# A change to a kernel

A Trainium2 kernel in Tile for eight cores. Each change is traced through the code before it is run; then its result is given, and at the end why.

## The inputs

From the reference program:

~~~python
D_MODEL = 1024
BATCH = 1
SEQ = 1024
DEPTH = 1
HEAD_DIM = 64
GRID_W = 64
NA_HEADS = 8
NA_KH_MAX = 8
NA_KW = 16
NA_QCB = NA_KW
NA_SPAN = 2 * NA_KW
SW_HEADS = 8
SW_KV_HEADS = 2
SW_WINDOW = 128
SW_BLOCK = 128
T5_BUCKETS = 32
T5_MAX_DIST = 128
FFN_HIDDEN = -(-8 * D_MODEL // (3 * 256)) * 256
A_W = NA_HEADS * HEAD_DIM
B_QW = SW_HEADS * HEAD_DIM
B_KVW = SW_KV_HEADS * HEAD_DIM
IN_WIDTHS = [A_W, A_W, A_W, B_QW, B_KVW, B_KVW, D_MODEL, D_MODEL]
IN_WIDTH = sum(IN_WIDTHS)
IN_SPLITS = list(np.cumsum(IN_WIDTHS)[:-1])
RMS_EPS = 1e-6
NEG_INF = -1e30
kernel_name = "hybrid_natten_swa_gated_encoder_block"
_drawn_inputs = setup_float32
def setup_float32(seed: int = 0) -> dict:
    key = jax.random.key(0)
    ks = jax.random.split(key, 18)
    f32 = jnp.float32
    def w(k, shape, fan_in):
        return jax.random.normal(k, shape, f32) * fan_in ** -0.5
    def gain(k, shape):
        return 1.0 + 0.05 * jax.random.normal(k, shape, f32)
    return {
        "x": jax.random.normal(ks[0], (BATCH, SEQ, D_MODEL), f32),
        "norm_mix": gain(ks[1], (DEPTH, D_MODEL)),
        "w_in": w(ks[2], (DEPTH, D_MODEL, IN_WIDTH), D_MODEL),
        "q_norm_a": gain(ks[3], (DEPTH, HEAD_DIM)),
        "k_norm_a": gain(ks[4], (DEPTH, HEAD_DIM)),
        "rpb_a": 0.1 * jax.random.normal(ks[5], (DEPTH, 2 * NA_KH_MAX - 1, 2 * NA_KW - 1, NA_HEADS), f32),
        "q_norm_b": gain(ks[6], (DEPTH, HEAD_DIM)),
        "k_norm_b": gain(ks[7], (DEPTH, HEAD_DIM)),
        "sink_b": 1.0 + 0.5 * jax.random.normal(ks[8], (DEPTH, SW_HEADS), f32),
        "t5_table": 0.1 * jax.random.normal(ks[9], (T5_BUCKETS, SW_HEADS), f32),
        "w_branch_a": w(ks[10], (DEPTH, A_W, D_MODEL), A_W),
        "w_branch_b": w(ks[11], (DEPTH, B_QW, D_MODEL), B_QW),
        "w_out": w(ks[12], (DEPTH, D_MODEL, D_MODEL), D_MODEL),
        "norm_ffn": gain(ks[13], (DEPTH, D_MODEL)),
        "w_gate": w(ks[14], (DEPTH, D_MODEL, FFN_HIDDEN), D_MODEL),
        "w_up": w(ks[15], (DEPTH, D_MODEL, FFN_HIDDEN), D_MODEL),
        "w_down": w(ks[16], (DEPTH, FFN_HIDDEN, D_MODEL), FFN_HIDDEN),
    }
def setup_float32(seed=0):
    import zlib
    import numpy as np
    out = dict(_drawn_inputs(seed))
    spreads = {}
    factors = {'norm_mix': 5.489,
     'q_norm_a': 8.0,
     'k_norm_a': 8.0,
     'rpb_a': 6.878,
     'q_norm_b': 8.0,
     'k_norm_b': 8.0,
     'sink_b': 8.0,
     't5_table': 8.0,
     'norm_ffn': 6.508}
    for name, (base, spread) in spreads.items():
        noise = np.random.default_rng([zlib.crc32(name.encode()), seed]).standard_normal(out[name].shape)
        drawn = base * np.exp(spread * noise) if base else spread * noise
        out[name] = __import__('jax').numpy.asarray(drawn.astype(out[name].dtype))
    for name, factor in factors.items():
        out[name] = (out[name] * factor).astype(out[name].dtype)
    return out
def setup_inputs():
    return {k: jnp.asarray(v).astype(jnp.bfloat16) for k, v in setup_float32(0).items()}
~~~

## The kernel

This version passes the check below.

~~~python
import numpy as np
import ml_dtypes
import concourse.bass as bass
from concourse import mybir
BF = mybir.dt.bfloat16
F16 = mybir.dt.float16
F32 = mybir.dt.float32
AF = mybir.ActivationFunctionType
ALU = mybir.AluOpType
AX = mybir.AxisListType
ALL = ("core_a", "core_b", "hbm")
GROUPS = [list(range(8))]
NEG = -1e30
EPS = 1e-6
SPAN = [0, 8, 24, 32]
TYPE = [0, 1, 1, 2]
NRING = 24
HOLD = 5
def input_shard_spec():
    return {
        "x": (None, ALL, None),
        "rpb_a": (None, None, None, ALL),
        "sink_b": (None, ALL),
        "t5_table": (None, ALL),
    }
def _t5_onehot():
    rel = np.arange(-128, 129)
    half, max_exact = 16, 8
    ret = (rel > 0).astype(np.int32) * half
    n = np.abs(rel)
    large = max_exact + (np.log(np.maximum(n, 1) / max_exact) / np.log(128 / max_exact) * (half - max_exact)).astype(np.int32)
    large = np.minimum(large, half - 1)
    bucket = ret + np.where(n < max_exact, n, large)
    oh = np.zeros((33, 512), np.float32)
    oh[32] = NEG
    for i, b in enumerate(bucket):
        oh[b, 127 + i] = 1.0
        oh[32, 127 + i] = 0.0
    return oh.astype(ml_dtypes.bfloat16)
def kernel(tc, ins, outs):
    nc = tc.nc
    ET = mybir.EngineType
    pid = nc.partition_id()
    out = outs[0][0]
    x = ins["x"][0]
    w_in = ins["w_in"][0]
    c_onehot = nc.inline_tensor(_t5_onehot(), name="c_onehot")
    c_neg = nc.inline_tensor(np.full((16, 3 * 15 * 32), NEG, np.float32).astype(ml_dtypes.bfloat16), name="c_neg")
    c_ident = nc.inline_tensor(np.eye(128, dtype=np.float16), name="c_ident")
    sel_np = np.zeros((2, 64, 4, 2, 32), np.float32)
    for j in range(4):
        for r in range(2):
            for c in range(32):
                sel_np[r, SPAN[j] + c, j, r, c] = 1.0
    cb_np = np.concatenate([np.eye(128), np.eye(128)[::-1], sel_np.reshape(128, 256)], axis=1)
    c_b = nc.inline_tensor(cb_np.astype(ml_dtypes.bfloat16), name="c_b")
    rskew = nc.dram_tensor("rskew", [3, 16, 15, 32], BF)
    tbrow = nc.dram_tensor("tbrow", [1, 512], BF)
    with tc.sbuf_pool(name="const", bufs=1) as cp, \
         tc.sbuf_pool(name="work", bufs=2) as wp, \
         tc.sbuf_pool(name="ring", bufs=1) as rp, \
         tc.psum_pool(name="ps", bufs=1) as pp, \
         tc.manual_schedule(engines={ET.PE, ET.Activation, ET.DVE, ET.Pool, ET.SP}):
        def ps(tag, shape=(128, 512), dt=F32):
            return pp.tile(list(shape), dt, tag=tag, bufs=2, name="ps_" + tag)
        def f32t():
            return wp.tile([128, 512], F32, tag="f4", bufs=4, name="f4")
        nc.scalar.preload_act_table_set("natural_log_exp_and_others")
        nc.scalar.dma_start(out=rskew.ap().rearrange("a b c d -> (a b c d)").rearrange("(p f) -> p f", p=16), in_=c_neg[:, :])
        x_own = cp.tile([128, 1024], BF, name="x_own")
        nc.sync.dma_start(out=x_own[:], in_=x)
        wv = w_in.rearrange("(k p) c -> p k c", p=128)
        kv = pid // 4
        wq = [cp.tile([128, 8, 128], BF, name=f"wq{i}") for i in range(3)]
        for i, offs in enumerate(((pid * 64, pid * 64 + 1536), (pid * 64 + 512, kv * 64 + 2048), (kv * 64 + 2176, pid * 64 + 1024))):
            if i == 2:
                rt = ins["rpb_a"][0, 0:1, 0:1, 0:1]
                def src(off, ap):
                    return bass.AP(tensor=rt.tensor, offset=rt.offset + off, ap=ap)
                def dst(off, ap):
                    return bass.AP(tensor=rskew.ap().tensor, offset=off, ap=ap)
                TS = 16 * 480
                nc.sync.dma_start(out=dst(TS, [[481, 16], [32, 15], [1, 16]]), in_=src(7, [[0, 16], [31, 15], [1, 16]]))
                nc.sync.dma_start(out=dst(8 * 480, [[481, 8], [32, 15], [1, 16]]), in_=src(7, [[0, 8], [31, 15], [1, 16]]))
                nc.sync.dma_start(out=dst(2 * TS + 8, [[481, 9], [32, 15], [1, 16]]), in_=src(7, [[0, 9], [31, 15], [1, 16]]))
                nc.sync.dma_start(out=dst(0, [[32, 15], [480, 8], [1, 16]]), in_=src(15, [[31, 15], [-1, 8], [1, 16]]))
                nc.sync.dma_start(out=dst(2 * TS + 9 * 480 + 16, [[32, 15], [480, 7], [1, 16]]), in_=src(6, [[31, 15], [-1, 7], [1, 16]]))
            for h, off in enumerate(offs):
                nc.sync.dma_start(out=wq[i][:, :, h * 64:(h + 1) * 64], in_=wv[:, :, bass.ds(off, 64)])
        ident = cp.tile([128, 128], F16, name="ident")
        nc.scalar.dma_start(out=ident[:], in_=c_ident[:, :])
        g_rows = cp.tile([16, 128], BF, name="g_rows")
        nc.scalar.dma_start(out=g_rows[0:8], in_=ins["norm_mix"][0].rearrange("(k p) -> k p", p=128))
        nc.scalar.dma_start(out=g_rows[8:16], in_=ins["norm_ffn"][0].rearrange("(k p) -> k p", p=128))
        cb = cp.tile([128, 512], BF, name="cb")
        identb, flip, sel = cb[:, 0:128], cb[:, 128:256], cb[:, 256:512].rearrange("p (j c) -> p j c", j=4)
        onehot = cp.tile([33, 512], BF, name="onehot")
        t5 = cp.tile([33, 1], BF, name="t5")
        nc.scalar.dma_start(out=onehot[:], in_=c_onehot[:, :])
        gains = cp.tile([128, 2], BF, name="gains")
        sink = cp.tile([128, 1], BF, name="sink")
        hTo = [cp.tile([128, 2, 128], F16, name=f"hTo{h}") for h in range(4)]
        hT = [cp.tile([128, 8, 2, 128], F16, tag=f"big{h}", name=f"hT{h}") for h in range(4)]
        wgi = rp.tile([128, 8, 256], BF, tag="ring", bufs=NRING, name="wgi")
        with tc.collective(replica_groups=GROUPS, shared_outs=[h[:] for h in hT], sems=4) as cc:
            nc.gpsimd.dma_start(out=t5[0:32], in_=ins["t5_table"][:, :])
            warm = cp.tile([128, 512], BF, name="warm")
            nc.vector.memset(warm[:], 0.0)
            eps1 = cp.tile([128, 1], F32, name="eps1")
            nc.vector.memset(eps1[:], EPS)
            nc.vector.memset(t5[32:33], 1.0)
            blk64 = cp.tile([128, 128], BF, name="blk64")
            nc.vector.memset(blk64[:], 0.0)
            for h in range(2):
                nc.vector.memset(blk64[h * 64:(h + 1) * 64, h * 64:(h + 1) * 64], 1.0 / 64)
            ones = cp.tile([128, 128], BF, name="ones")
            nc.vector.memset(ones[:], 1.0 / 1024)
            bias_r = cp.tile([128, 2, 3, 384], BF, tag="br", name="bias_r")
            nc.vector.memset(bias_r[:], NEG)
            def warm_up(n):
                for _ in range(n):
                    w_ps = ps("s")
                    nc.tensor.matmul(w_ps[:], lhsT=warm[:, 0:128], rhs=warm[:], start=True, stop=True)
            ss = cp.tile([128, 2], F32, name="ss")
            junk = wp.tile([128, 1024], BF, tag="junk", bufs=1, name="junk")
            nc.scalar.activation(junk[:, 0:512], x_own[:, 0:512], AF.Square, accum_out=ss[:, 0:1])
            nc.vector.tensor_tensor_reduce(out=junk[:, 512:1024], in0=x_own[:, 512:1024], in1=x_own[:, 512:1024], scale=1.0, scalar=0.0,
                                           op0=ALU.mult, op1=ALU.add, accum_out=ss[:, 1:2])
            ssb = cp.tile([128, 1], F32, name="ssb")
            nc.vector.tensor_scalar(out=ssb[:], in0=ss[:, 1:2], scalar1=1.0 / 1024, scalar2=EPS, op0=ALU.mult, op1=ALU.add)
            rx = cp.tile([128, 1], F32, name="rx")
            nc.scalar.activation(rx[:], ss[:, 0:1], AF.Ln, bias=ssb[:], scale=1.0 / 1024)
            nc.scalar.activation(rx[:], rx[:], AF.Exp, scale=-0.5)
            ho = wp.tile([128, 1024], F16, tag="x", bufs=5, name="ho")
            warm_up(8)
            gt_ps = ps("tp", (128, 16), F16)
            g16 = cp.tile([16, 128], F16, name="g16")
            nc.vector.tensor_copy(g16[:], g_rows[:])
            nc.tensor.transpose(gt_ps[:], g16[:], ident[0:16, 0:16])
            gT = cp.tile([128, 16], F16, name="gT")
            nc.vector.tensor_copy(gT[:], gt_ps[:])
            g_mix, g_ffn = gT[:, 0:8], gT[:, 8:16]
            nc.vector.tensor_scalar(out=ho[:, 0:512], in0=x_own[:, 0:512], scalar1=rx[:], scalar2=None, op0=ALU.mult)
            nc.scalar.activation(ho[:, 512:1024], x_own[:, 512:1024], AF.Copy, scale=rx[:])
            sent = []
            for h in range(4):
                if h % 2 == 0:
                    tp = ps("tp", (128, 4, 128), F16)
                    for k in range(4):
                        nc.tensor.transpose(tp[:, k], ho[:, (2 * h + k) * 128:(2 * h + k + 1) * 128], ident[:])
                nc.vector.tensor_tensor(out=hTo[h][:], in0=tp[:, 2 * (h % 2):2 * (h % 2) + 2], in1=g_mix[:, 2 * h:2 * h + 2].unsqueeze(2).to_broadcast([128, 2, 128]), op=ALU.mult)
                d = hT[h][:].rearrange("p r k t -> p r (k t)")
                inc = cc.remote_dma_broadcast_einops(d, hTo[h][:].rearrange("p k t -> p (k t)"), remote_sem=cc.sems[h], repeat="R p f -> S p R f")
                sent.append((d, inc))
            tb_ps = ps("o")
            nc.tensor.matmul(tb_ps[0:1, :], lhsT=t5[:], rhs=onehot[:], start=True, stop=True)
            tb_sb = cp.tile([1, 512], BF, name="tb_sb")
            nc.scalar.copy(tb_sb[:], tb_ps[0:1, :])
            warm_up(5)
            for h, (d, inc) in enumerate(sent):
                cc.wait_inc(cc.sems[h], inc, acquire=[d])
        nc.gpsimd.dma_start(out=tbrow[:, :], in_=tb_sb[:])
        for i, (n, p0) in enumerate((("q_norm_a", 0), ("k_norm_a", 0), ("q_norm_b", 64), ("k_norm_b", 64))):
            nc.gpsimd.dma_start(out=gains[p0:p0 + 64, i % 2:i % 2 + 1], in_=ins[n][0].rearrange("(p o) -> p o", o=1))
        nc.gpsimd.dma_start(out=sink[:], in_=ins["sink_b"][0:1, 0:1].to_broadcast([128, 1]))
        nc.gpsimd.dma_start(out=cb[:], in_=c_b[:, :])
        bias_f = cp.tile([128, 384], BF, name="bias_f")
        for r in range(16):
            if r == 8:
                nc.sync.dma_start(out=wgi[:], in_=wv[:, :, bass.ds(pid * 256 + 2304, 256)])
                nc.sync.dma_start(out=bias_f[:], in_=bass.AP(tensor=tbrow.ap().tensor, offset=0, ap=[[1, 128], [1, 384]]))
            g, rs = r // 8, min(max(r - 4, 0), 8)
            c0 = (rs - 4 * g) * 32
            p0 = (r - 8 * g) * 16
            nc.sync.dma_start(out=bias_r[p0:p0 + 16, g, :, c0:c0 + 256],
                              in_=dst((rs - r + 7) * 32, [[480, 16], [TS, 3], [1, 256]]))
        bias_b = cp.tile([128, 384], BF, name="bias_b")
        gain = cp.tile([128, 1], F32, name="gain")
        nc.vector.scalar_tensor_tensor(out=gain[:], in0=gains[:, 0:1], scalar=-0.125, in1=gains[:, 1:2], op0=ALU.mult, op1=ALU.mult)
        nsink = cp.tile([128, 1], F32, name="nsink")
        nc.vector.tensor_scalar(out=nsink[:], in0=sink[:], scalar1=-1.0, scalar2=None, op0=ALU.mult)
        sb_mid = [cp.tile([128, 385], F32, name=f"sb_mid{i}") for i in range(3)]
        sb_end = [cp.tile([128, 257], F32, name=f"sb_end{i}") for i in range(2)]
        for s in sb_mid:
            nc.vector.tensor_copy(s[:, 384:385], nsink[:])
        for s in sb_end:
            nc.vector.tensor_copy(s[:, 256:257], nsink[:])
        def ring(shape, src_ap, name, hold=False):
            t_ = rp.tile(shape, BF, tag="ring", bufs=NRING, name=name)
            if hold:
                nc.vector.memset(t_[0:1, 0:1, 0:1], 0.0)
            nc.sync.dma_start(out=t_[:], in_=src_ap)
            return t_
        wab = []
        wba_v = ins["w_branch_a"][0].rearrange("(h d) n -> d h n", d=64)
        wbb_v = ins["w_branch_b"][0].rearrange("(h d) n -> d h n", d=64)
        for i in range(4):
            t_ = rp.tile([128, 2, 1024], BF, tag="ring", bufs=NRING, name="wab")
            nc.sync.dma_start(out=t_[0:64], in_=wba_v[:, 2 * i:2 * i + 2])
            nc.sync.dma_start(out=t_[64:128], in_=wbb_v[:, 2 * i:2 * i + 2])
            wab.append(t_)
        wo_v = ins["w_out"][0].rearrange("(k p) n -> p k n", p=128)
        wo = [ring([128, 2, 1024], wo_v[:, 2 * i:2 * i + 2], "wo") for i in range(4)]
        wg_v = ins["w_gate"][0].rearrange("(k p) n -> p k n", p=128)
        wu_v = ins["w_up"][0].rearrange("(k p) n -> p k n", p=128)
        wd_v = ins["w_down"][0].rearrange("(k p) n -> p k n", p=128)
        ffn_w = []
        def load_ffn(j):
            gt = ring([128, 8, 256], wg_v[:, :, j * 256:(j + 1) * 256], "gt", j == HOLD)
            ut = ring([128, 8, 256], wu_v[:, :, j * 256:(j + 1) * 256], "ut")
            ffn_w.append((gt, ut))
        for j in range(HOLD):
            load_ffn(j)
        qT = cp.tile([128, 1024], F16, name="qT")
        kT = cp.tile([128, 1024], F16, name="kT")
        qv = qT[0:64].rearrange("p (g j r c) -> p g j r c", g=2, j=4, r=8)
        kvw = kT[0:64].rearrange("p (r c) -> p r c", c=64)
        v_a = cp.tile([128, 4, 4, 64], BF, name="v_a")
        v_t = cp.tile([128, 8, 128], BF, name="v_t")
        pjs, rss, sqs = {}, {}, {}
        def mm_qk(h, i, ks=range(8)):
            if (h, i) not in pjs:
                pjs[h, i] = ps("s" if (h, i) == (1, 0) else "pj")
            for k in ks:
                nc.tensor.matmul(pjs[h, i][:], lhsT=wq[i][:, k], rhs=hT[k // 2][:, 4 * h:4 * h + 4, k % 2], start=(k == 0), stop=(k == 7))
        def sq_qk(h, i):
            sq = wp.tile([128, 512], BF, tag="sq", bufs=3, name="sq")
            nc.scalar.activation(sq[:], pjs[h, i][:], AF.Square)
            sqs[h, i] = sq
        def ms_qk(h, i):
            ms = ps("tp")
            nc.tensor.matmul(ms[:], lhsT=blk64, rhs=sqs[h, i][:], start=True, stop=True)
            ln = f32t()
            nc.scalar.activation(ln[:], ms[:], AF.Ln, bias=eps1[:])
            rs = f32t()
            nc.scalar.activation(rs[:], ln[:], AF.Exp, scale=-0.5)
            rss[h, i] = rs
        def nm_qk(h, i):
            pj, rs = pjs[h, i], rss[h, i]
            if i:
                nc.vector.scalar_tensor_tensor(out=kT[:, h * 512:(h + 1) * 512], in0=pj[:], scalar=gain[:], in1=rs[:], op0=ALU.mult, op1=ALU.mult)
            else:
                nc.vector.tensor_tensor(out=qT[64:128, h * 512:(h + 1) * 512], in0=pj[64:128], in1=rs[64:128], op=ALU.mult)
        def nm_qa(h):
            pj, rs = pjs[h, 0], rss[h, 0]
            nc.vector.tensor_tensor(out=qv[:, h], in0=pj[0:64].rearrange("p (r j c) -> p j r c", r=8, j=4),
                                    in1=rs[0:64].rearrange("p (r j c) -> p j r c", r=8, j=4), op=ALU.mult)
        pvs = {}
        def mm_v(t):
            if t % 4 == 0:
                pvs[t // 4] = ps("o", (128, 4, 128))
            for k in range(8):
                nc.tensor.matmul(pvs[t // 4][:, t % 4], lhsT=hT[k // 2][:, t, k % 2], rhs=wq[2][:, k], start=(k == 0), stop=(k == 7))
        def ev_v(t):
            (nc.vector.tensor_copy if t < 4 else nc.scalar.copy)(v_t[:, t:t + 4], pvs[t // 4][:])
        def mm_sel(G):
            pv = ps("tp")
            for g in range(G, G + 2):
                for j in range(4):
                    for r2 in range(2):
                        c = (g - G) * 256 + j * 64
                        nc.tensor.matmul(pv[r2 * 64:(r2 + 1) * 64, c:c + 64], lhsT=sel[:, j], rhs=v_t[:, 2 * g + r2, 64:128], start=True, stop=True)
            nc.scalar.copy(v_a[:, G:G + 2], pv[:].rearrange("p (g j d) -> p g j d", g=2, j=4))
        OT = cp.tile([128, 8, 128], BF, name="OT")
        OTf = OT[:].rearrange("p s t -> p (s t)")
        blk = {}
        def st_score(kind, n):
            s_ps = ps("s")
            if kind == "a":
                g, j = n // 4, n % 4
                nk = ne = 384
                nc.tensor.matmul(s_ps[:, 0:nk], lhsT=qT[0:64, n * 128:(n + 1) * 128],
                                 rhs=kvw[:, 4 * g:4 * g + nk // 32, SPAN[j]:SPAN[j] + 32], start=True, stop=True)
                s = wp.tile([128, 384], F32, tag="s", bufs=2, name="s")
                bias, init = bias_r[:, g, TYPE[j], 0:nk], 1e30
                vs = [v_a[:, g + c, j] for c in range(3)]
            else:
                lo, hi = max(0, n - 1), min(8, n + 2)
                nk = (hi - lo) * 128
                ne = nk + 1
                b0 = (lo - n + 1) * 128
                nc.tensor.matmul(s_ps[:, 0:nk], lhsT=qT[64:128, n * 128:(n + 1) * 128], rhs=kT[64:128, lo * 128:hi * 128], start=True, stop=True)
                s = sb_end[n // 7] if n in (0, 7) else sb_mid[n % 3]
                bias, init = bias_b[:, b0:b0 + nk], nsink[:]
                vs = [v_t[:, lo + c, 0:64] for c in range(hi - lo)]
            blk[kind, n] = (s_ps, s, bias, init, nk, ne, vs)
        def st_exp(kind, n):
            s_ps, s, bias, init, nk, ne, vs = blk[kind, n]
            m = wp.tile([128, 1], F32, tag="m", bufs=4, name="m")
            nc.vector.tensor_tensor_reduce(out=s[:, 0:nk], in0=s_ps[:, 0:nk], in1=bias, scale=1.0, scalar=init,
                                           op0=ALU.add, op1=ALU.min, accum_out=m[:])
            p = wp.tile([128, 385], F16, tag="p", bufs=4, name="p")
            sm = wp.tile([128, 1], F32, tag="sm", bufs=4, name="sm")
            nc.scalar.activation(p[:, 0:ne], s[:, 0:ne], AF.Exp, bias=m[:], scale=-1.0, accum_out=sm[:])
            blk[kind, n] = [p, nk, vs, sm]
        def st_rec(kind, n):
            sm = blk[kind, n][3]
            rs = wp.tile([128, 1], F32, tag="rs", bufs=4, name="rs")
            nc.vector.reciprocal(rs[:], sm[:])
            blk[kind, n][3] = rs
        def st_norm(kind, n):
            p, nk, vs, rs = blk[kind, n]
            pn = wp.tile([128, 384], F16, tag="pn", bufs=3, name="pn")
            nc.vector.tensor_scalar(out=pn[:, 0:nk], in0=p[:, 0:nk], scalar1=rs[:], scalar2=None, op0=ALU.mult)
            blk[kind, n] = [pn, nk, vs]
        tps = {}
        def st_pt(i):
            bl = steps[i]
            tp = ps("tp", (128, 6, 128), F16)
            pT = wp.tile([128, 6, 128], F16, tag="pT", bufs=2, name="pT")
            w = 0
            for kn in bl:
                pn, nk, vs = blk[kn][:3]
                blk[kn] = (pn, nk, vs, pT, w)
                for c in range(nk // 128):
                    nc.tensor.transpose(tp[:, w + c], pn[:, c * 128:(c + 1) * 128], ident[:])
                w += nk // 128
            tps[i] = (tp, pT, w)
        def st_ev(i):
            tp, pT, w = tps[i]
            if i % 2:
                nc.scalar.copy(pT[:, 0:w], tp[:, 0:w])
            else:
                nc.vector.tensor_copy(pT[:, 0:w], tp[:, 0:w])
        o_of = {}
        def st_o(i):
            for kind, n in steps[i]:
                if n % 4 == 0:
                    o_of[kind, n // 4] = ps("o")
            todo = [(c, kn) for c in range(3) for kn in steps[i]]
            if len({kind for kind, n in steps[i]}) == 1:
                todo.sort(key=lambda u: u[1])
            for c, (kind, n) in todo:
                pn, nk, vs, pT, w = blk[kind, n]
                o = o_of[kind, n // 4][0:64] if kind == "a" else o_of[kind, n // 4][64:128]
                if c < len(vs):
                    nc.tensor.matmul(o[:, (n % 4) * 128:(n % 4 + 1) * 128], lhsT=vs[c], rhs=pT[:, w + c], start=(c == 0), stop=(c == len(vs) - 1))
        def st_ot(kind, n):
            h = n // 4
            o = o_of[kind, h][0:64] if kind == "a" else o_of[kind, h][64:128]
            if n % 2:
                n0 = n % 4 - 1
                if kind == "a":
                    nc.vector.tensor_copy(OTf[0:64, h * 512:(h + 1) * 512].rearrange("p (r j c) -> p j r c", r=8, j=4)[:, n0:n0 + 2],
                                          o.rearrange("p (j r c) -> p j r c", j=4, r=8)[:, n0:n0 + 2])
                else:
                    nc.scalar.copy(OTf[64:128, (n - 1) * 128:(n + 1) * 128], o[:, n0 * 128:(n0 + 2) * 128])
        egs = [cp.tile([128, 8, 128], F16, name=f"egs{i}") for i in range(2)]
        eg = cp.tile([128, 2, 8, 128], F16, name="eg")
        gp_of = {}
        def st_gate(q):
            u, k = q // 8, q % 8
            i, h = u // 2, u % 2
            if k == 0:
                gp_of[u] = ps("pj")
            nc.tensor.matmul(gp_of[u][:], lhsT=wgi[:, k, i * 128:(i + 1) * 128], rhs=hT[k // 2][:, 4 * h:4 * h + 4, k % 2], start=(k == 0), stop=(k == 7))
        def st_tanh(u):
            i, h = u // 2, u % 2
            nc.scalar.activation(egs[i][:, 4 * h:4 * h + 4], gp_of[u][:].rearrange("p (s t) -> p s t", s=4), AF.Tanh, scale=0.5)
        def send_gate(cc, i):
            return cc.remote_dma_broadcast_einops(eg[:, i], egs[i][:], remote_sem=cc.sems[i], rearrange="R p S t -> S p R t")
        for p in range(4):
            for h, i in ((0, 0), (0, 1), (1, 0)):
                mm_qk(h, i, (2 * p, 2 * p + 1))
        steps = [[("b", 0)], [("b", 1)], [("b", 2)]] + [[("a", i), ("b", i + 3)] for i in range(5)] + [[("a", 5), ("a", 6)], [("a", 7)]]
        gq = [0]
        def gates(n):
            for _ in range(n):
                if gq[0] < 32:
                    st_gate(gq[0])
                    gq[0] += 1
                    if gq[0] % 8 == 0 and gq[0] > 8:
                        st_tanh(gq[0] // 8 - 1)
        def negate(g):
            nc.vector.tensor_scalar(out=bias_r[:, g], in0=bias_r[:, g], scalar1=-1.0, scalar2=None, op0=ALU.mult)
        def scores(n):
            for kn in steps[n] if n < len(steps) else []:
                st_score(*kn)
        def normalize(n):
            for st in (st_rec, st_norm):
                for kn in steps[n] if 0 <= n < len(steps) else []:
                    st(*kn)
        orecv = wp.tile([128, 8, 128], BF, tag="x", bufs=5, name="orecv")
        with tc.collective(replica_groups=GROUPS, shared_outs=[eg[:, 0], eg[:, 1], orecv[:]], sems=3) as cc:
            negate(0)
            sq_qk(0, 0)
            sq_qk(0, 1)
            ms_qk(0, 0)
            mm_v(0)
            ms_qk(0, 1)
            for t in range(1, 4):
                mm_v(t)
            nm_qk(0, 0)
            nm_qa(0)
            ev_v(0)
            nm_qk(0, 1)
            sq_qk(1, 0)
            mm_v(4)
            mm_v(5)
            bb_ps = ps("tp")
            nc.tensor.matmul(bb_ps[:, 0:384], lhsT=flip, rhs=bias_f[:], start=True, stop=True)
            nc.vector.tensor_scalar(out=bias_b[:], in0=bb_ps[:, 0:384], scalar1=-1.0, scalar2=None, op0=ALU.mult)
            mm_qk(1, 1, range(4))
            ms_qk(1, 0)
            scores(0)
            mm_qk(1, 1, range(4, 8))
            sq_qk(1, 1)
            st_exp(*steps[0][0])
            nm_qk(1, 0)
            nm_qa(1)
            mm_v(6)
            mm_v(7)
            ms_qk(1, 1)
            scores(1)
            st_exp(*steps[1][0])
            gates(8)
            normalize(0)
            nm_qk(1, 1)
            scores(2)
            st_exp(*steps[2][0])
            st_pt(0)
            ev_v(4)
            normalize(1)
            negate(1)
            mm_sel(0)
            st_ev(0)
            mm_sel(2)
            st_tanh(0)
            st_pt(1)
            scores(3)
            incs = {}
            for n in range(3, 12):
                for kn in steps[n] if n < len(steps) else []:
                    st_exp(*kn)
                normalize(n - 1)
                if n - 2 < len(steps):
                    st_ev(n - 2)
                scores(n + 1)
                gates(2)
                if n - 3 < len(steps):
                    st_o(n - 3)
                gates(2)
                if n - 1 < len(steps):
                    st_pt(n - 1)
                if 0 <= n - 3 < len(steps):
                    for kn in steps[n - 3]:
                        st_ot(*kn)
                for i in range(2):
                    if gq[0] >= 16 * (i + 1) and i not in incs:
                        incs[i] = send_gate(cc, i)
            st_o(9)
            st_ot(*steps[9][0])
            incs[2] = cc.remote_dma_broadcast_einops(orecv[:], OT[:], remote_sem=cc.sems[2], rearrange="R p S t -> S p R t")
            for i, d in enumerate((eg[:, 0], eg[:, 1], orecv[:])):
                cc.wait_inc(cc.sems[i], incs[i], acquire=[d])
        warm_up(5)
        nc.scalar.preload_act_table_set("natural_log_exp_and_others")
        for j in range(HOLD, 11):
            load_ffn(j)
        dn_w = []
        for hf in range(2):
            for i in range(0, 22, 4):
                n = min(4, 22 - i)
                dn_w.append(ring([128, n, 512], wd_v[:, i:i + n, hf * 512:(hf + 1) * 512], "dn"))
        yT = wp.tile([128, 8, 128], BF, tag="x", bufs=5, name="yT")
        f = lambda a: a.rearrange("p i t -> p (i t)")
        for hf in range(2):
            pa_ = ps("s", (128, 4, 128))
            pb_ = ps("pj", (128, 4, 128))
            for i in range(4):
                c = hf * 4 + (0, 2, 1, 3)[i]
                for r in range(8):
                    nc.tensor.matmul(pa_[:, i], lhsT=wab[r // 2][0:64, r % 2, c * 128:(c + 1) * 128], rhs=orecv[0:64, r], start=(r == 0), stop=(r == 7))
                    nc.tensor.matmul(pb_[:, i], lhsT=wab[r // 2][64:128, r % 2, c * 128:(c + 1) * 128], rhs=orecv[64:128, r], start=(r == 0), stop=(r == 7))
            ya, yb = f32t(), f32t()
            nc.vector.scalar_tensor_tensor(out=ya[:].rearrange("p (i t) -> p i t", i=2), in0=eg[:, :, 2 * hf:2 * hf + 2].rearrange("p i r t -> p i (r t)"), scalar=1.0, in1=pa_[:].rearrange("p (i r) t -> p i (r t)", i=2), op0=ALU.add, op1=ALU.mult)
            nc.vector.scalar_tensor_tensor(out=yb[:].rearrange("p (i t) -> p i t", i=2), in0=eg[:, :, 4 + 2 * hf:6 + 2 * hf].rearrange("p i r t -> p i (r t)"), scalar=1.0, in1=pb_[:].rearrange("p (i r) t -> p i (r t)", i=2), op0=ALU.add, op1=ALU.mult)
            nc.vector.tensor_tensor(out=f(yT[:, hf * 4:hf * 4 + 4]), in0=ya[:], in1=yb[:], op=ALU.add)
        x2 = cp.tile([128, 1024], F32, tag="br", name="x2")
        x2b = wp.tile([128, 1024], BF, tag="x", bufs=5, name="x2b")
        h2T = wp.tile([128, 8, 128], BF, tag="x", bufs=5, name="h2T")
        sqT = wp.tile([128, 8, 128], BF, tag="x", bufs=5, name="sqT")
        po = [ps("o") for _ in range(2)]
        for ks in (range(4), range(4, 8)):
            for hf in range(2):
                for k in ks:
                    nc.tensor.matmul(po[hf][:], lhsT=yT[:, k - k % 4 + (0, 2, 1, 3)[k % 4]], rhs=wo[k // 2][:, k % 2, hf * 512:(hf + 1) * 512], start=(k == 0), stop=(k == 7))
        def resid(o, hf):
            nc.vector.scalar_tensor_tensor(out=o[:, hf * 512:(hf + 1) * 512], in0=po[hf][:], scalar=0.5, in1=x_own[:, hf * 512:(hf + 1) * 512], op0=ALU.mult, op1=ALU.add)
        resid(x2b, 0)
        resid(x2b, 1)
        for hf in range(2):
            tp = ps("tp", (128, 4, 128), BF)
            for k in range(4):
                nc.tensor.transpose(tp[:, k], x2b[:, hf * 512 + k * 128:hf * 512 + (k + 1) * 128], identb)
            nc.vector.tensor_tensor(out=h2T[:, hf * 4:hf * 4 + 4], in0=tp[:], in1=g_ffn[:, hf * 4:hf * 4 + 4].unsqueeze(2).to_broadcast([128, 4, 128]), op=ALU.mult)
            nc.scalar.activation(sqT[:, hf * 4:hf * 4 + 4], tp[:], AF.Square)
        resid(x2, 0)
        resid(x2, 1)
        rB = cp.tile([128, 128], F32, name="rB")
        def row_scale():
            ms = ps("tp")
            for k in range(8):
                nc.tensor.matmul(ms[:, 0:128], lhsT=ones, rhs=sqT[:, k], start=(k == 0), stop=(k == 7))
            lnB = cp.tile([128, 128], F32, name="lnB")
            nc.scalar.activation(lnB[:], ms[:, 0:128], AF.Ln, bias=eps1[:])
            nc.scalar.activation(rB[:], lnB[:], AF.Exp, scale=-0.5)
            nc.scalar.preload_act_table(AF.Silu)
        us = cp.tile([128, 22, 128], BF, name="us")
        for j in range(11):
            pg = ps("pj" if j % 2 else "s", (128, 4, 128))
            for wi, wt in enumerate(ffn_w[j]):
                for i in range(2):
                    for k in range(8):
                        nc.tensor.matmul(pg[:, wi * 2 + i], lhsT=wt[:, k, i * 128:(i + 1) * 128], rhs=h2T[:, k], start=(k == 0), stop=(k == 7))
            if j == 0:
                row_scale()
            gu = f32t()
            g4 = gu[:].rearrange("p (i t) -> p i t", i=4)
            nc.vector.tensor_tensor(out=g4, in0=pg[:], in1=rB[:].unsqueeze(1).to_broadcast([128, 4, 128]), op=ALU.mult)
            sl = wp.tile([128, 2, 128], F32, tag="sl", bufs=2, name="sl")
            nc.scalar.activation(sl[:], g4[:, 0:2], AF.Silu)
            nc.vector.tensor_tensor(out=us[:, 2 * j:2 * j + 2], in0=g4[:, 2:4], in1=sl[:], op=ALU.mult)
        every = [cp.tile([128, 8, 256], BF, tag=f"big{i}", name="every") for i in range(4)]
        ov = out.rearrange("(r p) f -> p r f", p=128)
        with tc.collective(replica_groups=GROUPS, shared_outs=[e[:] for e in every], sems=4) as cc:
            incs = []
            for i in range(4):
                acc = ps("o" if i < 2 else "tp")
                w0, hf = i % 2 * 256, i // 2
                for k in range(22):
                    nc.tensor.matmul(acc[:, 0:256], lhsT=us[:, k], rhs=dn_w[hf * 6 + k // 4][:, k % 4, w0:w0 + 256], start=(k == 0), stop=(k == 21))
                res = cp.tile([128, 256], BF, name=f"res{i}")
                nc.vector.tensor_tensor(out=res[:], in0=acc[:, 0:256], in1=x2[:, i * 256:(i + 1) * 256], op=ALU.add)
                incs.append(cc.remote_dma_broadcast_einops(every[i][:], res[:], remote_sem=cc.sems[i], repeat="R p f -> S p R f"))
            for i in range(4):
                cc.wait_inc(cc.sems[i], incs[i], acquire=[every[i][:]])
        for i in range(4):
            nc.scalar.dma_start(out=ov[:, :, i * 256:(i + 1) * 256], in_=every[i][:])
~~~

## The check

Each version is built for the chip and then run in the instruction-level simulator with its race detector on. The run must end, and the outputs must be finite and agree with the reference within bounds. A version can fail by a data race, a semaphore race, a deadlock, NaN or inf, wrong values, a read of memory that it has not written, or a refusal by the build. The simulator fills memory that was never written with NaN and refuses most reads of bytes that still belong to an earlier tile. Tile gives a tile its slot at its first write; tiles of one tag take their slots in the order in which the code first writes them, while other ready work may be reordered; a deadlock over slots is found when the kernel is built.

## Change 1, to the kernel above

~~~diff
--- before.py
+++ after.py
@@ -15,7 +15,7 @@
 SPAN = [0, 8, 24, 32]
 TYPE = [0, 1, 1, 2]
 NRING = 24
-HOLD = 5
+HOLD = 7
 def input_shard_spec():
     return {
         "x": (None, ALL, None),
@@ -66,13 +66,14 @@
         def f32t():
             return wp.tile([128, 512], F32, tag="f4", bufs=4, name="f4")
         nc.scalar.preload_act_table_set("natural_log_exp_and_others")
-        nc.scalar.dma_start(out=rskew.ap().rearrange("a b c d -> (a b c d)").rearrange("(p f) -> p f", p=16), in_=c_neg[:, :])
         x_own = cp.tile([128, 1024], BF, name="x_own")
         nc.sync.dma_start(out=x_own[:], in_=x)
         wv = w_in.rearrange("(k p) c -> p k c", p=128)
         kv = pid // 4
         wq = [cp.tile([128, 8, 128], BF, name=f"wq{i}") for i in range(3)]
         for i, offs in enumerate(((pid * 64, pid * 64 + 1536), (pid * 64 + 512, kv * 64 + 2048), (kv * 64 + 2176, pid * 64 + 1024))):
+            for h, off in enumerate(offs):
+                nc.sync.dma_start(out=wq[i][:, :, h * 64:(h + 1) * 64], in_=wv[:, :, bass.ds(off, 64)])
             if i == 2:
                 rt = ins["rpb_a"][0, 0:1, 0:1, 0:1]
                 def src(off, ap):
@@ -85,25 +86,26 @@
                 nc.sync.dma_start(out=dst(2 * TS + 8, [[481, 9], [32, 15], [1, 16]]), in_=src(7, [[0, 9], [31, 15], [1, 16]]))
                 nc.sync.dma_start(out=dst(0, [[32, 15], [480, 8], [1, 16]]), in_=src(15, [[31, 15], [-1, 8], [1, 16]]))
                 nc.sync.dma_start(out=dst(2 * TS + 9 * 480 + 16, [[32, 15], [480, 7], [1, 16]]), in_=src(6, [[31, 15], [-1, 7], [1, 16]]))
-            for h, off in enumerate(offs):
-                nc.sync.dma_start(out=wq[i][:, :, h * 64:(h + 1) * 64], in_=wv[:, :, bass.ds(off, 64)])
+        g_rows = cp.tile([16, 128], BF, name="g_rows")
+        nc.scalar.dma_start(out=g_rows[0:8], in_=ins["norm_mix"][0].rearrange("(k p) -> k p", p=128))
         ident = cp.tile([128, 128], F16, name="ident")
         nc.scalar.dma_start(out=ident[:], in_=c_ident[:, :])
-        g_rows = cp.tile([16, 128], BF, name="g_rows")
-        nc.scalar.dma_start(out=g_rows[0:8], in_=ins["norm_mix"][0].rearrange("(k p) -> k p", p=128))
         nc.scalar.dma_start(out=g_rows[8:16], in_=ins["norm_ffn"][0].rearrange("(k p) -> k p", p=128))
         cb = cp.tile([128, 512], BF, name="cb")
         identb, flip, sel = cb[:, 0:128], cb[:, 128:256], cb[:, 256:512].rearrange("p (j c) -> p j c", j=4)
         onehot = cp.tile([33, 512], BF, name="onehot")
         t5 = cp.tile([33, 1], BF, name="t5")
-        nc.scalar.dma_start(out=onehot[:], in_=c_onehot[:, :])
         gains = cp.tile([128, 2], BF, name="gains")
         sink = cp.tile([128, 1], BF, name="sink")
         hTo = [cp.tile([128, 2, 128], F16, name=f"hTo{h}") for h in range(4)]
         hT = [cp.tile([128, 8, 2, 128], F16, tag=f"big{h}", name=f"hT{h}") for h in range(4)]
         wgi = rp.tile([128, 8, 256], BF, tag="ring", bufs=NRING, name="wgi")
         with tc.collective(replica_groups=GROUPS, shared_outs=[h[:] for h in hT], sems=4) as cc:
+            nc.gpsimd.dma_start(out=rskew.ap().rearrange("a b c d -> (a b c d)").rearrange("(p f) -> p f", p=16), in_=c_neg[:, :])
             nc.gpsimd.dma_start(out=t5[0:32], in_=ins["t5_table"][:, :])
+            nc.gpsimd.dma_start(out=onehot[:], in_=c_onehot[:, :])
+            bias_r = cp.tile([128, 2, 3, 384], BF, tag="br", name="bias_r")
+            nc.gpsimd.memset(bias_r[:], NEG)
             warm = cp.tile([128, 512], BF, name="warm")
             nc.vector.memset(warm[:], 0.0)
             eps1 = cp.tile([128, 1], F32, name="eps1")
@@ -115,8 +117,6 @@
                 nc.vector.memset(blk64[h * 64:(h + 1) * 64, h * 64:(h + 1) * 64], 1.0 / 64)
             ones = cp.tile([128, 128], BF, name="ones")
             nc.vector.memset(ones[:], 1.0 / 1024)
-            bias_r = cp.tile([128, 2, 3, 384], BF, tag="br", name="bias_r")
-            nc.vector.memset(bias_r[:], NEG)
             def warm_up(n):
                 for _ in range(n):
                     w_ps = ps("s")
@@ -132,7 +132,7 @@
             nc.scalar.activation(rx[:], ss[:, 0:1], AF.Ln, bias=ssb[:], scale=1.0 / 1024)
             nc.scalar.activation(rx[:], rx[:], AF.Exp, scale=-0.5)
             ho = wp.tile([128, 1024], F16, tag="x", bufs=5, name="ho")
-            warm_up(8)
+            warm_up(9)
             gt_ps = ps("tp", (128, 16), F16)
             g16 = cp.tile([16, 128], F16, name="g16")
             nc.vector.tensor_copy(g16[:], g_rows[:])
@@ -145,10 +145,10 @@
             sent = []
             for h in range(4):
                 if h % 2 == 0:
-                    tp = ps("tp", (128, 4, 128), F16)
+                    tps = [ps("tp" if h else "pj", (128, 2, 128), F16) for _ in range(2)]
                     for k in range(4):
-                        nc.tensor.transpose(tp[:, k], ho[:, (2 * h + k) * 128:(2 * h + k + 1) * 128], ident[:])
-                nc.vector.tensor_tensor(out=hTo[h][:], in0=tp[:, 2 * (h % 2):2 * (h % 2) + 2], in1=g_mix[:, 2 * h:2 * h + 2].unsqueeze(2).to_broadcast([128, 2, 128]), op=ALU.mult)
+                        nc.tensor.transpose(tps[k // 2][:, k % 2], ho[:, (2 * h + k) * 128:(2 * h + k + 1) * 128], ident[:])
+                nc.vector.tensor_tensor(out=hTo[h][:], in0=tps[h % 2][:], in1=g_mix[:, 2 * h:2 * h + 2].unsqueeze(2).to_broadcast([128, 2, 128]), op=ALU.mult)
                 d = hT[h][:].rearrange("p r k t -> p r (k t)")
                 inc = cc.remote_dma_broadcast_einops(d, hTo[h][:].rearrange("p k t -> p (k t)"), remote_sem=cc.sems[h], repeat="R p f -> S p R f")
                 sent.append((d, inc))
@@ -166,14 +166,13 @@
         nc.gpsimd.dma_start(out=cb[:], in_=c_b[:, :])
         bias_f = cp.tile([128, 384], BF, name="bias_f")
         for r in range(16):
-            if r == 8:
-                nc.sync.dma_start(out=wgi[:], in_=wv[:, :, bass.ds(pid * 256 + 2304, 256)])
-                nc.sync.dma_start(out=bias_f[:], in_=bass.AP(tensor=tbrow.ap().tensor, offset=0, ap=[[1, 128], [1, 384]]))
             g, rs = r // 8, min(max(r - 4, 0), 8)
             c0 = (rs - 4 * g) * 32
             p0 = (r - 8 * g) * 16
             nc.sync.dma_start(out=bias_r[p0:p0 + 16, g, :, c0:c0 + 256],
                               in_=dst((rs - r + 7) * 32, [[480, 16], [TS, 3], [1, 256]]))
+        nc.sync.dma_start(out=bias_f[:], in_=bass.AP(tensor=tbrow.ap().tensor, offset=0, ap=[[1, 128], [1, 384]]))
+        nc.sync.dma_start(out=wgi[:], in_=wv[:, :, bass.ds(pid * 256 + 2304, 256)])
         bias_b = cp.tile([128, 384], BF, name="bias_b")
         gain = cp.tile([128, 1], F32, name="gain")
         nc.vector.scalar_tensor_tensor(out=gain[:], in0=gains[:, 0:1], scalar=-0.125, in1=gains[:, 1:2], op0=ALU.mult, op1=ALU.mult)
~~~

### Trace

1. Hunks in diff order.
 - `HOLD` 5 to 7: pool tag `ring` (24 slots), SP queue, the one-element DVE memset.
 - The `c_neg` fill of DRAM `rskew` leaves the ACT queue at the top of the kernel.
 - The `wq[i]` loads move ahead of the five `rskew` writes within trip i = 2.
 - `g_rows[0:8]` loads before `ident`; the `onehot` load leaves ACT.
 - Inside the first collective, Pool gains the `rskew` fill, the `onehot` load and the memset of `bias_r` (formerly DVE).
 - `warm_up(8)` becomes 9 (tag `s`).
 - One `tp` tile of four transposes becomes two tiles of two, tags `pj` and then `tp`.
 - The loads of `bias_f` and `wgi` move after the 16 `bias_r` loads, `bias_f` first.

2. `HOLD`: can the ring cycle? First writes in order: wgi 0, wab 1-4, wo 5-8, gt/ut of j = 0..6 at 9-22. That makes 23 tiles in 24 slots, so no load before the branches waits for a release. gt of j = 7 is tile 23 and takes the last free slot; its memset `nc.vector.memset(t_[0:1, 0:1, 0:1], 0.0)` stands on DVE after the attention code. ut of j = 7 is tile 24 and needs a release, wgi's being the first, after the gate matmuls already ahead of it in program order. dn tiles are 31-42, the last reusing a slot of an early ffn or wo tile, whose readers are PE matmuls needing only earlier loads. No SP load printed after these feeds those readers, so no cycle appears. The slot size is unchanged.

3. `wq` order: the loads write `wq[i][:, :, h*64:(h+1)*64]` for both h, as before. They are read in `mm_qk` and `mm_v` much later. Nothing depends on their place relative to the `rskew` writes. Closed.

4. `g_rows` and `onehot`: `g16` copies all 16 rows, both halves still written ahead in code. `onehot` is written by `nc.gpsimd.dma_start(out=onehot[:], ...)` before `rhs=onehot[:]` in the `tb_ps` matmul. DRAM to SBUF in one dtype is legal on Pool.

5. `bias_r` memset on Pool: an SBUF bf16 tile, 2304 elements per partition, legal for GpSimd, which cannot access PSUM. The 16 SP loads into `bias_r` come later in code and overlap it, so Tile orders them behind it.

6. Transposes: trip h = 0 makes two `pj` tiles, `[128, 2, 128]` F16, 512 bytes each, padded to a bank. k = 0,1 go to `tps[0]` and k = 2,3 to `tps[1]`; h = 0 reads `tps[0]`, h = 1 reads `tps[1]`. Trip h = 2 makes two `tp` tiles; k = 0..3 read columns 512..1023 of `ho`, and h = 2, 3 read `tps[0]`, `tps[1]`. The `gt_ps` tile held one `tp` slot and is read by the copy into `gT` earlier. Four tags times two buffers still make eight banks. The later `tps = {}` rebinds the name before `st_pt` is called. `mm_qk(0, 0)` takes a `pj` bank after the multiplies have read it. Closed. The ninth `warm_up` only rotates `s`.

7. `bias_f` and `wgi`: `bias_f` reads `tbrow`, written by `nc.gpsimd.dma_start(out=tbrow[:, :], in_=tb_sb[:])` earlier in code. `wgi` remains the first tile written under `ring`, since the wab loads follow. Closed.

8. The fill of `rskew`: does it still precede the writes of the real biases? Before, the order in code was fill (ACT), then five SP writes through `dst(...)`, then the `bias_r` reads. Now the five SP writes are in trip i = 2, outside the collective, and the fill comes afterwards: `nc.gpsimd.dma_start(out=rskew..., in_=c_neg[:, :])`. Its extent is 16 x 1440 = 23040 elements, and `rskew` has 3·16·15·32 = 23040, so it covers the whole tensor.

9. Are fill and writes ordered? Tile tracks write-after-write from the access history in program order, so the fill on Pool is made to wait for the five SP writes. The earlier code needed the same tracking on this DRAM tensor, across the ACT and SP queues. Thus the fill lands last and erases every bias. The 16 loads, `in_=dst((rs - r + 7) * 32, [[480, 16], [TS, 3], [1, 256]])`, follow the fill and fetch only NEG.

10. What does an all-NEG `bias_r` give? -1e30 in bf16: 1e30 / 2^99 = 1.5777, times 128 = 201.95, rounded to 202, so 1.578125 · 2^99, about 1.00025e30. `negate(g)` turns every element to +1.00025e30. In `st_exp` for kind "a", s = score + bias; the score vanishes in fp32, so every s = 1.00025e30. `init` is 1e30, an fp32 immediate, and seeds the min (in kind "b" the same operand carries `nsink`). So m = min(1e30, 1.00025e30) = 1e30.

11. The activation computes exp(m - s) = exp(about -2.5e26), which is 0 for all 384 columns, and `sm` = 0. `nc.vector.reciprocal(rs[:], sm[:])` gives inf, and `pn = p * rs` is 0 · inf = NaN. In the code before, a row had real biases within its window, so m was an ordinary score and sm at least 1. Here every row of every "a" block is hit. The NaN goes through transpose and the `st_o` matmul into `OT`, and by `orecv` to the output.

12. Weighing: steps 2 to 7 close. Step 8 is certain on each schedule, since dependency tracking itself enforces the wrong order; a race is therefore not expected. The lost biases would be merely wrong values if m equalled s, but bf16 rounding puts s above the seed, so inf in `rs` and NaN in `pn` should appear first.

Verdict before the run: it produces NaN or inf (chance of passing: 3 in 100).

### Result

The version produced NaN or inf.

~~~text
concourse.bass_interp.WorkerFailure: Worker process crashed during simulation: 1 (exit code 1), 2 (exit code 1), 3 (exit code 1), 4 (exit code 1), 5 (exit code 1), 6 (exit code 1), 7 (exit code 1), 8 (exit code 1)
Worker 1 raised bass_rust.NonfiniteError: rs_624 has 128 nonfinite elements, 100%
(The other workers' errors are in this exception's `raised`, and on stderr.)
~~~

## Trying a fix

Steps 8 to 11 found this fault. The message's `rs_624`, with 128 nonfinite elements (100%), is a `[128, 1]` tile `rs` from `st_rec`, the reciprocal of a zero `sm`. A repair must put the Pool fill of `rskew` ahead of the five `dst(...)` writes in code.

~~~diff
--- before.py
+++ after.py
@@ -67,4 +67,5 @@
             return wp.tile([128, 512], F32, tag="f4", bufs=4, name="f4")
         nc.scalar.preload_act_table_set("natural_log_exp_and_others")
+        nc.gpsimd.dma_start(out=rskew.ap().rearrange("a b c d -> (a b c d)").rearrange("(p f) -> p f", p=16), in_=c_neg[:, :])
         x_own = cp.tile([128, 1024], BF, name="x_own")
         nc.sync.dma_start(out=x_own[:], in_=x)
@@ -102,5 +103,4 @@
         wgi = rp.tile([128, 8, 256], BF, tag="ring", bufs=NRING, name="wgi")
         with tc.collective(replica_groups=GROUPS, shared_outs=[h[:] for h in hT], sems=4) as cc:
-            nc.gpsimd.dma_start(out=rskew.ap().rearrange("a b c d -> (a b c d)").rearrange("(p f) -> p f", p=16), in_=c_neg[:, :])
             nc.gpsimd.dma_start(out=t5[0:32], in_=ins["t5_table"][:, :])
             nc.gpsimd.dma_start(out=onehot[:], in_=c_onehot[:, :])
~~~

With the fill first in code, the five SP writes wait for it and the 16 `bias_r` loads then fetch real biases, so every "a" row has an ordinary minimum and `sm` of at least about 1. The fill stays on Pool, and no tile or space total changes. The remaining risk is a second fault hidden by the NaN, as in the split transposes; the slot and bank counts close. Chance of passing: 93 in 100.

The patched version passed the check.

The patched version passed, which confirms that the fill's place in code was the fault; it was not run on a chip. The patch cures it. The fill stays on Pool but leaves the first collective, so that part of the change is given up. Moving the five `dst(...)` copies behind the fill, inside the collective, is another place to mend, untried. The hunks kept passed together, none was tested alone.

## Why change 1 failed

Tile orders overlapping writes to a tensor in program order (a Tile rule), so the write printed last decides the bytes. Before the change the fill was printed above the five `dst(...)` copies of `rpb_a`, and that placing alone kept the biases. A chip would lose them too in the failing version, since the order is built into the program; by the arithmetic of steps 10 and 11 `pn` would be NaN there (not run).

The trace in hindsight. The forecast was right. Steps 8 and 9 decided it, and steps 10 and 11 gave the arithmetic down to the infinite `rs`. Those two cut two figures short: the bf16 value is 1.00026e30, where they have 1.00025e30, and the exponent is about -2.56e26, where step 11 has -2.5e26; neither changes the outcome. The patched version keeps the changes of steps 2 to 7, which settles them together for the check.

To carry over. When a full-tensor fill of a DRAM scratch is moved to another queue or block, check that it still stands in code before the partial writes it underlies. Tile's ordering by program order will faithfully make a late fill erase them.
